# A change to a kernel

A Trainium2 kernel in raw Bass. Each change is traced through the code before it is run; then its result is given, and at the end why.

## The inputs

From the reference program:

~~~python
D_MODEL = 1024
BATCH = 1
SEQ = 512
DEPTH = 1
GRID_W = 64
CTX_LEN = 256
MIX_W = D_MODEL
NA_HEADS = 8
NA_HEAD_DIM = 64
NA_W = NA_HEADS * NA_HEAD_DIM
NA_KH = 8
NA_KW = 16
SGU_GROUPS = 8
SGU_W = MIX_W - NA_W
SGU_GROUP_DIM = SGU_W // SGU_GROUPS
SGU_CHUNK = 128
IN_COLS = 3 * NA_W + 2 * SGU_W
N_GROUPS = 4
EXPERTS_PER_GROUP = 4
N_EXPERTS = N_GROUPS * EXPERTS_PER_GROUP
TOP_K = 2
D_EXPERT = D_MODEL // 2
N_MOD = 6
EPS = 1e-6
DEPTH_2 = 2
D_MIX = D_MODEL
D_CONV = D_MIX // 4
D_LRU = D_MIX // 4
D_ATTN = D_MIX // 2
CONV_KERNEL = 31
LRU_HEADS = 4
LRU_HEAD_DIM = D_LRU // LRU_HEADS
LRU_CONV = 4
LRU_C = 8.0
HEAD_DIM = 64
N_Q_HEADS = D_ATTN // HEAD_DIM
N_KV_HEADS = 2
GQA_REP = N_Q_HEADS // N_KV_HEADS
KV_DIM = N_KV_HEADS * HEAD_DIM
WINDOW = 128
BLOCK = 128
REL_BUCKETS = 32
REL_MAX_DIST = 128
D_FF = 2816
ALPHA = (2.0 * DEPTH_2) ** 0.25
BETA = (8.0 * DEPTH_2) ** -0.25
LN_EPS = 1e-5
D_IN = 2 * D_CONV + 2 * D_LRU + D_ATTN + 2 * KV_DIM
def setup_inputs(seed=0):
    out = dict(first_inputs(seed))
    for name, value in second_inputs(seed + 1).items():
        if name != "x":
            out[name + "_2"] = value
    return out
def setup_inputs(seed=0):
    import zlib
    import numpy as np
    out = dict(_drawn_inputs(seed))
    spreads = {}
    factors = {'q_gain': 8.0,
     'k_gain': 8.0,
     'rpb': 8.0,
     'sgu_ln': 200.0,
     'sgu_b': 200.0,
     'out_gain': 16.587,
     'rg_b': 200.0,
     're_b': 200.0,
     'conv_dw_b_2': 8.0,
     'conv_ln_g_2': 3.138,
     'conv_ln_b_2': 8.0,
     'lru_conv_b_2': 3.857,
     'lru_ba_2': 64.0,
     'lru_bx_2': 31.638,
     'attn_sinks_2': 23.436,
     'rg_w': 2.889,
     're_w': 3.533,
     'w1': 2.746,
     'rel_bias_2': 2.782}
    for name, (base, spread) in spreads.items():
        noise = np.random.default_rng([zlib.crc32(name.encode()), seed]).standard_normal(out[name].shape)
        drawn = base * np.exp(spread * noise) if base else spread * noise
        out[name] = __import__('jax').numpy.asarray(drawn.astype(out[name].dtype))
    for name, factor in factors.items():
        out[name] = (out[name] * factor).astype(out[name].dtype)
    return out
~~~

## The kernel

This version passes the check below. Parts that the changes do not touch are left out, as marked.

~~~python
import concourse.bass as bass
from concourse import mybir
from contextlib import ExitStack
import numpy as np
import math
f32 = mybir.dt.float32
f32r = mybir.dt.float32r
ALU = mybir.AluOpType
ACT = mybir.ActivationFunctionType
AX = mybir.AxisListType
ds = bass.ds
P = 128
SEQ = 512
D = 1024
KC = D // P
TB = SEQ // P
HALF = 512
# ... lines 18 to 27 left out
N_LAYER = 2 * N_FFN + N_MIN + N_MOUT
# ... lines 29 to 32 left out
QH = 8
BAND = 2 * P
# ... lines 35 to 37 left out
DIST = 3 * P
CTX = 256
CB_ = CTX // P
EPS = 1e-6
NCOL = 5
NB_ROWS = 8
GRID = 64
# ... lines 45 to 47 left out
GROUPS, EPG, EXPERTS = 4, 4, 16
D_EXP = 512
MAX_BLOCKS = 23
N_WIN = 4 * 7
AW = 512
AN = D // AW
N_FIRST = N_WIN + 8
class Tile:
    def __init__(self, at, pairs=0):
        self.at, self.pairs, self.slot = at, pairs, at % 2
    def plus(self, n):
        return self.at + n + 2 * self.pairs
    def loads(self):
        return 16 * (self.at // 2 + 1) + 16 * self.pairs
class DistanceRows:
    def __init__(self, nc, sb, sem, A, PS):
        self.nc, self.A, self.PS = nc, A, PS
        self.rows = nc.dram_tensor("dist_rows", [QH, P, DIST], f32, kind="Internal").ap()
# ... lines 66 to 85 stand in the diff
    pass
def shared(nc, ctx):
    S = Shared()
    sb = lambda n, shape, dt=f32: ctx.enter_context(nc.sbuf_tensor(n, shape, dt))
    sem = lambda n: ctx.enter_context(nc.semaphore(n))
    S.xtok = sb("xtok", [P, TB, D])
    S.xT_hi = sb("xT_hi", [P, KC, SEQ], f32r)
    S.xT_lo = sb("xT_lo", [P, KC, SEQ], f32r)
    S.raw = sb("w_raw", [P, 2, D])
    S.whi = sb("w_part_hi", [P, 2, D], f32r)
    S.wlo = sb("w_part_lo", [P, 2, D], f32r)
    S.ident = sb("identity", [P, P])
    S.PS = ctx.enter_context(nc.psum_tensor("PS", [P, 8, 512], f32))
    S.w_loaded = [sem("w_loaded0"), sem("w_loaded1")]
    S.w_hi, S.w_lo, S.w_used = sem("w_hi_ready"), sem("w_lo_ready"), sem("w_used")
    return S
def first_block(nc, ctx0, S, A, stop=None):
    xtok, xT_hi, xT_lo, raw, whi, wlo, ident, PS = S.xtok, S.xT_hi, S.xT_lo, S.raw, S.whi, S.wlo, S.ident, S.PS
# ... lines 104 to 106 left out
    def sem(n):
        own_sems.append(nc.alloc_semaphore(n))
        return own_sems[-1]
    def sb(c, n, shape, dt=f32):
        return c.enter_context(nc.sbuf_tensor(n, shape, dt))
    def load_tile(sp, t, src):
        if t.plus(-1) > 0:
            sp.wait_ge(w_lo, t.plus(-1))
        sp.dma_start(raw[:, t.slot, :].rearrange("p (a n) -> p a n", n=src.shape[-1]), src).then_inc(w_loaded[t.slot], 16)
    def split_hi(t):
        nc.scalar.wait_ge(w_loaded[t.slot], t.loads())
        if t.plus(-1) > 0:
            nc.scalar.wait_ge(w_used, t.plus(-1))
        nc.scalar.activation(whi[:, t.slot, :], raw[:, t.slot, :], ACT.Copy).then_inc(w_hi, 1)
    def split_lo(t):
        nc.vector.wait_ge(w_hi, t.plus(1))
        nc.vector.tensor_tensor(wlo[:, t.slot, :], raw[:, t.slot, :], whi[:, t.slot, :].bitcast(f32), ALU.subtract).then_inc(w_lo, 1)
    def product(out, a, a_at, b, b_at, first, last):
        nc.tensor.matmul(out, a[0][a_at], b[0][b_at], start=first, stop=False)
        nc.tensor.matmul(out, a[0][a_at], b[1][b_at], start=False, stop=False)
        return nc.tensor.matmul(out, a[1][a_at], b[0][b_at], start=False, stop=last)
    W = (whi, wlo)
    XT = (xT_hi, xT_lo)
# ... lines 130 to 158 left out
    turns = [("f", 0, 0), ("f", 1, 1), ("r", 3, shf_new), ("r", 4, scf_new), ("r", 5, gf_new), ("r", 2, ga_row)]
    with nc.Block() as block:
# ... lines 161 to 175 left out
        def _(pool):
            nc.gpsimd.memset(rpad[:, :], 0.0)
            nc.gpsimd.memset(eps6[:, :], EPS)
            pool.drain().then_inc(s_rps, 1)
# ... lines 180 to 205 left out
        def _(dve):
            dve.wait_ge(s_cb, 1)
            nc.vector.tensor_copy(scb[:, :, :], sc2[:, :, 0:1].to_broadcast([P, KC, P])).then_inc(s_scb, 1)
            for n, (kind, sec, dst) in enumerate(turns):
                for h in range(AN):
# ... lines 211 to 222 left out
                    if 0 < i <= 2 * AN:
                        k = i - 1
                        dve.wait_ge(s_mtr, k + 1)
                        at = slice(k % AN * (AW // P), (k % AN + 1) * (AW // P))
# ... lines 227 to 280 left out
    HC = (hc_hi, hc_lo)
    def chunk(i):
        kc, of_ctx = i % KC, i // KC
        src = PS[:, 4 + kc // 2, kc % 2 * CTX:(kc % 2 + 1) * CTX] if of_ctx else PS[:, kc, :]
# ... lines 285 to 287 left out
        src, b, s, (hi, _), full = chunk(i)
# ... lines 289 to 293 left out
        nc.scalar.activation(hi, src, ACT.Identity, bias=b, scale=s).then_inc(hi1, 1)
    def modulate_dve(dve, i):
        src, b, s, (hi, lo), full = chunk(i)
# ... lines 297 to 308 left out
    with nc.Block() as block:
        @block.sync
        def _(sp):
            w_in_tile = lambda n: load_tile(sp, Tile(n), A["w_in"][0, n % 4 * 2 * P:(n % 4 + 1) * 2 * P, cols[n // 4] * HALF:(cols[n // 4] + 1) * HALF].rearrange("(k p) n -> p k n", p=P))
            w_in_tile(0)
            w_in_tile(1)
            sp.dma_start(xn[:, TB:, :], A["ctx"][0].rearrange("(b p) d -> p b d", p=P)).then_inc(s_ctx, 16)
            sp.dma_start(ln_row[:, :], A["sgu_ln"][0].partition_broadcast(P)).then_inc(s_row, 16)
            sp.dma_start(qk_gain[:, :], A["qk_gainT"]).then_inc(s_row, 16)
            for n in range(2, N_WIN):
                w_in_tile(n)
        @block.gpsimd
        def _(pool):
# ... lines 322 to 328 left out
            for up in range(2):
                at = slice(up * GRID, (up + 1) * GRID)
# ... lines 331 to 334 left out
        def _(pe):
# ... lines 336 to 342 left out
            for n in range(N_WIN):
# ... lines 344 to 359 left out
                src, nb = (XT, TB) if g < NCOL else (HC, CB_)
# ... lines 361 to 366 left out
        def _(act):
# ... lines 368 to 379 left out
            for g in range(7):
# ... lines 381 to 396 left out
                d, fn = dst[g]
# ... lines 398 to 478 left out
    with nc.Block() as block:
        @block.sync
        def _(sp):
            sp.dma_start(wsT[:, :, :], A["sgu_wT"]).then_inc(s_w, 16)
            sp.dma_start(bsT[:, :], A["sgu_bT"]).then_inc(s_w, 16)
# ... lines 484 to 503 left out
        def _(act):
            for c in range(4):
                act.wait_ge(tq, 2 * c + 1)
                nc.scalar.activation(qT[:, c, :], PS[:, c, :], ACT.Copy, scale=qk_gain[:, 0:1]).then_inc(ev3, 1)
                act.wait_ge(tq, 2 * c + 2)
                nc.scalar.activation(kT[:, c, 0:SEQ], PS[:, 4 + c, :], ACT.Copy).then_inc(ev3, 1)
            for c in range(4):
                act.wait_ge(tq, 8 + c + 1)
                nc.scalar.activation(kT[:, c, SEQ:], PS[:, c, 0:CTX], ACT.Copy).then_inc(ev3, 1)
# ... lines 513 to 516 left out
            nc.scalar.activation(ssum[:, 0:TB], ssum[:, 0:TB], ACT.Sqrt, bias=eps6[:, 0:1], scale=1.0 / HALF).then_inc(sgr, 1)
        @block.vector
        def _(dve):
            for h in range(8):
                dve.wait_ge(sg, h // 2 * 2 + 2)
                u = ug[:, :, h * HD:(h + 1) * HD]
                nc.vector.scalar_tensor_tensor(u, PS[:, 4 + h // 2, (h % 2) * 256:(h % 2 + 1) * 256].rearrange("p (b d) -> p b d", d=HD), bsT[:, h:h + 1], u, ALU.add, ALU.mult).then_inc(so, 1)
            dve.wait_ge(sgr, 1)
            nc.vector.reciprocal(ssum[:, 0:TB], ssum[:, 0:TB])
            dve.drain()
            for b in range(TB):
                nc.vector.tensor_scalar(ug[:, b, :], ug[:, b, :], ssum[:, b:b + 1], None, ALU.mult)
    att = ExitStack()
# ... lines 530 to 532 left out
    flat_hi, flat_lo = (t[:, :, :].rearrange("p k n -> p (k n)") for t in (xT_hi, xT_lo))
# ... lines 534 to 539 left out
    pT = spare[:, 2 * NK:4 * NK].rearrange("p (s j q) -> p s j q", s=2, q=P)
    mx = sb(att, "row_max1", [P, 2, 2])
    nmx = sb(att, "neg_max1", [P, 2])
    dn = sb(att, "row_sum1", [P, 2, 2])
    rdn = sb(att, "row_inv1", [P, 4])
# ... lines 545 to 551 stand in the diff
        @block.gpsimd
        def _(pool):
# ... lines 554 to 567 stand in the diff
                    ch, p, b, s = unit(w)
                    if w % (2 * TB) == 0:
                        pe.wait_ge(a_st, HPI * c + ch + 1)
                    if w >= 2:
                        pe.wait_ge(a_pr, n + w - 1)
                    h, at = 2 * ch + p, slice(b * P, (b + 1) * P)
# ... lines 574 to 602 left out
        def _(act):
            with act.Fori(0, 4 // HPI) as c:
# ... lines 605 to 617 left out
                for w in range(UNITS):
# ... lines 619 to 622 left out
                    act.wait_ge(a_tr, n + w + 1)
                    if w >= 2:
                        act.wait_ge(a_o, n + w - 1)
                    nc.scalar.activation(pT[:, w % 2, 0:4, :].rearrange("p j q -> p (j q)"), PS[:, 4, :], ACT.Copy).then_inc(a_pt, 1)
# ... lines 627 to 632 stand in the diff
                    for p in range(2):
                        V.tensor_copy(k_hi[own[1 - p], 2 * ch + p, :].unsqueeze(1), kT[own[p], ds(HPI * c + ch, 1), :])
                    dve.wait_ge(a_q, HPI * c + ch + 1)
                    for p in range(2):
                        h, cc = 2 * ch + p, ds(HPI * c + ch, 1)
# ... lines 638 to 659 left out
                def finish(w):
                    ch, p, b, s = unit(w)
                    dve.wait_ge(a_o, n + w + 1)
                    V.tensor_scalar(ona[:, b, ds((2 * (HPI * c + ch) + p) * HD, HD)], PS[:, 6 + s, 0:HD], rdn[:, w % 4:w % 4 + 1], None, ALU.mult).then_inc(a_oo, 1)
# ... lines 664 to 678 left out
    with nc.Block() as block:
        @block.sync
        def _(sp):
            for n in range(8):
                half, kp = n // 4, n % 4
                load_tile(sp, Tile(N_WIN + n), A["w_out"][0, kp * 2 * P:(kp + 1) * 2 * P, half * HALF:(half + 1) * HALF].rearrange("(k p) n -> p k n", p=P))
# ... lines 685 to 731 left out
        def _(pe):
            for i in range(KC):
                kc = (i + 4) % KC
                src = ug if kc >= 4 else ona
# ... lines 736 to 757 left out
    moe = ExitStack()
    hf = sb(moe, "h_ffn", [P, TB, D])
    slots = sb(moe, "slots", [P, 2, TB])
    slot_i = sb(moe, "slot_index", [P, 2, TB], mybir.dt.int32)
# ... lines 762 to 767 stand in the diff
    hfT = sb(rt, "hfT", [P, KC, SEQ])
    rw = sb(rt, "router_w", [P, KC, 20])
    rb = sb(rt, "router_b", [P, 20])
    lower = sb(rt, "before", [P, P])
    ones = sb(rt, "ones_rt", [P, P])
    first4 = sb(rt, "first4", [P, 4])
    jrow = sb(rt, "block_numbers", [P, 24])
    lg = sb(rt, "logits", [P, TB, 20])
# ... lines 776 to 782 stand in the diff
    with nc.Block() as block:
        @block.sync
        def _(sp):
            for k, row in enumerate((shf_row, scf_row)):
                sp.dma_start(row[:, :], late_rows[k, :].partition_broadcast(P)).then_inc(late_loaded, 16)
            for d, n in ((rw[:, :, :], "router_w"), (lower[:, :], "before"), (first4[:, :], "first4"), (jrow[:, :], "jrow")):
                sp.dma_start(d, A[n]).then_inc(q_ld, 16)
# ... lines 790 to 795 stand in the diff
            nc.gpsimd.memset(r16[:, 5, 0, :], 1.0)
            pool.drain().then_inc(q_x, 1)
        @block.scalar
        def _(act):
            for b in range(TB):
                nc.scalar.activation(hfT[:, 2 * b:2 * b + 2, :].rearrange("p a n -> p (a n)"), xtok[:, b, :], ACT.Square, accum_out=ssum[:, b:b + 1])
            act.drain()
            nc.scalar.activation(ssum[:, 0:TB], ssum[:, 0:TB], ACT.Sqrt, bias=eps6[:, 0:1], scale=1.0 / D).then_inc(q_ss, 1)
            for kc in range(0, KC, 2):
                act.wait_ge(q_tr, kc + 1)
                nc.scalar.activation(hfT[:, kc, :], PS[:, kc, :], ACT.Copy).then_inc(q_ev, 1)
            act.wait_ge(q_e1, 1)
            nc.scalar.activation(r4[:, 1, :, :], r4[:, 0, :, :], ACT.Exp).then_inc(q_e2, 1)
            act.wait_ge(q_e1, 2)
            nc.scalar.activation(r1[:, 6, :], r1[:, 5, :], ACT.Exp).then_inc(q_e2, 1)
# ... lines 811 to 834 left out
        def _(dve):
            V = nc.vector
            TT, TS = V.tensor_tensor, V.tensor_scalar
            dr = dve.drain
# ... lines 839 to 845 left out
            for b in range(TB):
                TT(hf[:, b, :], hf[:, b, :], shf_row[:, :], ALU.add).then_inc(q_n, 1)
            for kc in range(1, KC, 2):
                dve.wait_ge(q_tr, kc + 1)
# ... lines 850 to 855 stand in the diff
            b4 = lambda a: a.unsqueeze(2).to_broadcast([P, TB, 4])
            def first_max(src, top, hot, t):
                V.tensor_reduce(top, src, AX.X, ALU.max)
                dr()
# ... lines 860 to 869 left out
            dr().then_inc(q_e1, 1)
# ... lines 871 to 884 left out
            dr().then_inc(q_e1, 1)
# ... lines 886 to 890 left out
            dr().then_inc(q_m, 1)
# ... lines 892 to 896 left out
            dr()
            V.reciprocal(gates[:, 0, :], r1[:, 8, :])
            dr()
            TT(gates[:, 1, :], gates[:, 0, :], r1[:, 6, :], ALU.mult)
# ... lines 901 to 919 stand in the diff
                dr()
# ... lines 921 to 942 stand in the diff
    sl = sb(ex, "silu_e", [P, D_EXP])
    hid = sb(ex, "hidden_e", [P, D_EXP])
# ... lines 945 to 1003 stand in the diff
                pe.wait_ge(e_xs, 16 * n)
# ... lines 1005 to 1110 stand in the diff
            pool.wait_ge(e_all, 1)
# ... lines 1112 to 1127 stand in the diff
                dve.drain()
                V.scalar_tensor_tensor(xtok[:, b, :], yB[:, b, :], gates[:, 1, b:b + 1], xtok[:, b, :], ALU.mult, ALU.add)
    fn.close()
    moe.close()
    ctx.close()
    nc.clear_and_free_semaphores(own_sems)
    nc.all_engine_barrier()
def second_block(nc, ctx, T0, S, A):
    xtok, xT_hi, xT_lo, raw, whi, wlo, ident, PS = S.xtok, S.xT_hi, S.xT_lo, S.raw, S.whi, S.wlo, S.ident, S.PS
    w_loaded, w_hi, w_lo, w_used = S.w_loaded, S.w_hi, S.w_lo, S.w_used
    def sem(n):
        return ctx.enter_context(nc.semaphore(n))
    def sb(c, n, shape, dt=f32):
        return c.enter_context(nc.sbuf_tensor(n, shape, dt))
    def load_tile(sp, t, src):
        sp.wait_ge(w_lo, t.plus(-1))
        sp.dma_start(raw[:, t.slot, :].rearrange("p (a n) -> p a n", n=src.shape[-1]), src).then_inc(w_loaded[t.slot], 16)
    def split_hi(t):
        nc.scalar.wait_ge(w_loaded[t.slot], t.loads())
        nc.scalar.wait_ge(w_used, t.plus(-1))
        nc.scalar.activation(whi[:, t.slot, :], raw[:, t.slot, :], ACT.Copy).then_inc(w_hi, 1)
    def split_lo(t):
        nc.vector.wait_ge(w_hi, t.plus(1))
        nc.vector.tensor_tensor(wlo[:, t.slot, :], raw[:, t.slot, :], whi[:, t.slot, :].bitcast(f32), ALU.subtract).then_inc(w_lo, 1)
    def product(out, a, a_at, b, b_at, first, last):
        nc.tensor.matmul(out, a[0][a_at], b[0][b_at], start=first, stop=False)
        nc.tensor.matmul(out, a[0][a_at], b[1][b_at], start=False, stop=False)
        return nc.tensor.matmul(out, a[1][a_at], b[0][b_at], start=False, stop=last)
    W = (whi, wlo)
    XT = (xT_hi, xT_lo)
# ... lines 1158 to 1166 left out
    def half_sums(bank, h):
        def of(b):
            at = xtok[:, b, h * HALF:(h + 1) * HALF]
# ... lines 1170 to 1227 left out
        def _(pool):
            nc.gpsimd.memset(eps[:, :], LN_EPS)
# ... lines 1230 to 1238 left out
    class Ahead:
        def __init__(self, tiles, src):
            self.tiles, self.src = tiles, src
# ... lines 1242 to 1244 left out
        def hi(self, i):
            if self.tiles:
                split_hi(self.tiles[i])
        def lo(self, i):
            if self.tiles:
                split_lo(self.tiles[i])
    def ffn(j, l, T, T_next):
# ... lines 1252 to 1254 left out
        with ExitStack() as c:
            h_hi = sb(c, f"h_hi{j}", [P, FC, SEQ], f32r)
            h_lo = sb(c, f"h_lo{j}", [P, FC, SEQ], f32r)
            silu = sb(c, f"silu{j}", [P, 2, SEQ])
            hsum = sb(c, f"hsum{j}", [P, 2, SEQ])
            H = (h_hi, h_lo)
            with nc.Block() as block:
# ... lines 1262 to 1316 left out
                def _(dve):
# ... lines 1318 to 1321 left out
                    for kc in range(KC):
                        dve.wait_ge(f["hi_ready"], v * KC + kc + 1)
                        src = PS[:, kc, :] if j == 0 else tmp[:, kc % 2, :]
# ... lines 1325 to 1359 left out
                def _(pool):
                    if j == 1:
                        residual_affine(pool, 3 * l + 2, f["tr_done"], KC * (v + 1))
                        pool.wait_ge(rows_loaded, 96 * (l + 1))
                        pool.wait_ge(odd_normalised, 2 * l + 1)
                        affine(nc.gpsimd, 1)
# ... lines 1366 to 1408 left out
        def _(pool):
            nc.gpsimd.memset(ones_ch[:, :], 1.0 / 256.0)
    def mixer(l, T, T_next):
# ... lines 1412 to 1415 left out
        with ExitStack() as c:
# ... lines 1417 to 1620 left out
            with nc.Block() as block:
                @block.sync
                def _(sp):
                    ahead_out.load(sp)
                @block.gpsimd
                def _(pool):
                    pool.wait_ge(m["tanh_out"], l + 1)
                    nc.gpsimd.tensor_tensor(xc[:, :, :], xc[:, :, :], i_g[:, :, :], ALU.mult)
                    pool.drain()
                    nc.gpsimd.tensor_scalar(i_g[:, :, :], th[:, :, :], 1.0, None, ALU.add).then_inc(m["divisor"], 1)
                @block.tensor
                def _(pe):
                    def scores(u):
                        p, at = u % 2, 2 * (u % 2)
# ... lines 1635 to 1789 left out
                def _(sp):
                    for n in range(2, N_MOUT):
                        load_tile(sp, T(N_MIN + n), mout_src(l, n))
                    ahead.load(sp)
# ... lines 1794 to 1872 left out
    at = np.arange(3 * P)
# ... lines 1874 to 1877 left out
    back = 2 * P - 1 - at
# ... lines 1879 to 1894 left out
    A = {n: g(n) for n in (
        "x", "ctx", "w_ada", "b_ada", "w_in", "rpb", "sgu_ln", "w_out", "rg_b", "re_b", "w1", "w3", "w2", "ffn_w_gate_2", "ffn_w_up_2",
        "ffn_w_down_2", "ln_g_2", "ln_b_2", "lru_wa_2", "lru_wx_2", "w_out_2")}
# ... lines 1898 to 1910 left out
    rows = [g("conv_dw_w_2")] + [g(n)[:, None] for n in ("conv_dw_b_2", "conv_ln_g_2", "conv_ln_b_2")] + [g("lru_conv_w_2")] + [
        g(n)[:, None] for n in ("lru_conv_b_2", "lru_ba_2", "lru_bx_2", "lru_lambda_2")]
# ... lines 1913 to 1917 left out
        S = shared(nc, ctx)
# ... lines 1919 to 1923 left out
            def _(sp):
                sp.dma_start(out[0].rearrange("(b p) d -> p b d", p=P), S.xtok[:, :, :]).then_inc(stored, 16)
                sp.wait_ge(stored, 16)
# ... lines 1927 to 1930 left out
    arrays, A = {}, {}
    for name, a in laid_out(inputs).items():
        arrays["in_" + name] = a
        A[name] = nc.dram_tensor("in_" + name, a.shape, mybir.dt.from_np(a.dtype), kind="ExternalInput").ap()
# ... lines 1935 to 1937 left out
~~~

## The check

Each version is built for the chip and then run in the instruction-level simulator with its race detector on. The run must end, and the outputs must be finite and agree with the reference within bounds. A version can fail by a data race, a semaphore race, a deadlock, NaN or inf, wrong values, a read of memory that it has not written, or a refusal by the build. The simulator fills memory that was never written with NaN and refuses most reads of bytes that still belong to an earlier tile.

## Change 1, to the kernel above

~~~diff
--- before.py
+++ after.py
@@ -66,20 +66,21 @@
         self.bucket_hot, self.relb = sb("bucket_hot", [32, DIST]), sb("relb", [32, QH])
         self.mask, self.by_dist = sb("distance_mask", [QH, DIST]), sb("by_dist", [QH, DIST])
         self.loaded, self.product, self.ready, self.stored = [sem("dist_" + n) for n in ("loaded", "product", "ready", "stored")]
-    def sync(self, sp):
+    def loads(self, sp):
         sp.dma_start(self.bucket_hot[:, :], self.A["bucket_hot"]).then_inc(self.loaded, 16)
         sp.dma_start(self.relb[:, :], self.A["rel_bias_2"]).then_inc(self.loaded, 16)
         sp.dma_start(self.mask[:, :], self.A["distance_mask"]).then_inc(self.loaded, 16)
+    def stores(self, sp):
         sp.wait_ge(self.ready, 1)
         for h in range(QH):
             sp.dma_start(self.rows[h:h + 1, :, :], self.by_dist[h:h + 1, :].unsqueeze(1).to_broadcast([1, P, DIST])).then_inc(self.stored, 16)
         sp.wait_ge(self.stored, 16 * QH)
     def tensor(self, pe):
         pe.wait_ge(self.loaded, 48)
-        self.nc.tensor.matmul(self.PS[0:QH, 0, 0:DIST], self.relb[:, :], self.bucket_hot[:, :], start=True, stop=True).then_inc(self.product, 1)
+        self.nc.tensor.matmul(self.PS[0:QH, 7, 0:DIST], self.relb[:, :], self.bucket_hot[:, :], start=True, stop=True).then_inc(self.product, 1)
     def vector(self, dve):
         dve.wait_ge(self.product, 1)
-        self.nc.vector.tensor_tensor(self.by_dist[:, :], self.PS[0:QH, 0, 0:DIST], self.mask[:, :], ALU.add).then_inc(self.ready, 1)
+        self.nc.vector.tensor_tensor(self.by_dist[:, :], self.PS[0:QH, 7, 0:DIST], self.mask[:, :], ALU.add).then_inc(self.ready, 1)
     def table(self):
         return bass.AP(self.rows.tensor, P - 1, [[DIST - 1, P], [P * DIST, QH], [1, BAND]])
 class Shared:
@@ -545,7 +546,8 @@
     ona = q_tok
     a_q, a_st, a_sc, a_mx, a_pr, a_tr, a_pt, a_ptv, a_o, a_oo = [sem("na_" + n) for n in ("hi_parts", "staged", "scores", "max", "probs", "ptr", "pt", "pt_v", "o", "out")]
     s_z, s_zd = sem("zeros_set"), sem("rows_cleared")
-    MIN_BLOCKS = 2 * SEQ // P
+    MIN_BLOCKS = EXPERTS
+    S.distance_rows = DistanceRows(nc, lambda n, shape: sb(att, n, shape), sem, A, PS)
     def unit(w):
         return w // (2 * TB), w // TB % 2, w % TB, w % 2
     with nc.Block() as block:
@@ -554,14 +556,17 @@
             nc.gpsimd.memset(vs[:, 0:2, :], 0.0).then_inc(s_z, 1)
         @block.sync
         def _(sp):
+            S.distance_rows.loads(sp)
             sp.wait_ge(s_z, 1)
             sp.dma_start(ys[MIN_BLOCKS * P:, :].rearrange("(j p) d -> p j d", p=P),
                          vs[:, 0:2, :].rearrange("p a n -> p (a n)").unsqueeze(1).to_broadcast([P, MAX_BLOCKS - MIN_BLOCKS, D])).then_inc(s_zd, 16)
             sp.dma_start(xs_rows.rearrange("(j p) d -> p j d", p=P),
                          vs[:, 0:2, :].rearrange("p a n -> p (a n)").unsqueeze(1).to_broadcast([P, MAX_BLOCKS + 1, D])).then_inc(s_zd, 16)
+            S.distance_rows.stores(sp)
             sp.wait_ge(s_zd, 32)
         @block.tensor
         def _(pe):
+            S.distance_rows.tensor(pe)
             with pe.Fori(0, 4 // HPI) as c:
                 n = c * UNITS
                 def scores(w):
@@ -627,6 +632,7 @@
         @block.vector
         def _(dve):
             V = nc.vector
+            S.distance_rows.vector(dve)
             with dve.Fori(0, 4 // HPI) as c:
                 n = c * UNITS
                 def lo_parts(ch):
@@ -762,6 +768,18 @@
     gates = sb(moe, "gates", [P, 2, TB])
     gf_row = sb(moe, "gf_row", [P, D])
     plan = sb(moe, "plan", [P, 32], mybir.dt.int32)
+    RAW, PART, FIRST, NT = 12, 6, 8, 12
+    raw_more = sb(moe, "expert_w_raw", [P, RAW - 2, D])
+    e_ld = [sem(f"ex_loaded{k}") for k in range(RAW)]
+    def e_raw(s):
+        s %= RAW
+        return raw_more[:, s, :] if s < RAW - 2 else raw[:, s - RAW + 2, :]
+    def load_up(sp, s, e, n):
+        src = A["w1" if n < 4 else "w3"][0, e, n % 4 * 2 * P:(n % 4 + 1) * 2 * P, :].rearrange("a (k p) n -> p (a k) n", p=P)
+        sp.dma_start(e_raw(s).rearrange("p (a n) -> p a n", n=D_EXP), src).then_inc(e_ld[s % RAW], 16)
+    def load_down(sp, s, e, k):
+        src = A["w2"][0, e, k * P:(k + 1) * P, :].rearrange("a (k p) n -> p (a k) n", p=P)
+        sp.dma_start(e_raw(s).rearrange("p (a n) -> p a n", n=D), src).then_inc(e_ld[s % RAW], 16)
     rt = ExitStack()
     shf_row, scf_row = sb(rt, "shf_row", [P, D]), sb(rt, "scf_row", [P, D])
     late_loaded, gf_loaded = sem("late_rows_loaded"), sem("gf_row_loaded")
@@ -776,7 +794,8 @@
     r4 = sb(rt, "r4", [P, 8, TB, 4])
     r1 = sb(rt, "r1", [P, 12, TB])
     r16 = sb(rt, "r16", [P, 6, TB, 16])
-    cnt = sb(rt, "counts", [P, 8, 16])
+    cnt = sb(rt, "counts", [P, 9, 16])
+    jmore = sb(rt, "block_constants", [P, 2, 24])
     bj = sb(rt, "by_block", [P, 24, 16])
     bjf = sb(rt, "by_block_sum", [P, 32])
     q_ld, q_ss, q_n, q_tr, q_ev, q_lg, q_e1, q_e2, q_m, q_rk, q_x, q_ev_v = [sem("rt_" + n) for n in ("loaded", "root", "norm", "tr", "evac", "logits", "exp1", "exp2", "mask", "rank", "in", "evac_v")]
@@ -790,6 +809,10 @@
             sp.dma_start(rb[:, 0:4], A["rg_b"][0].partition_broadcast(P)).then_inc(q_ld, 16)
             sp.dma_start(gf_row[:, :], late_rows[2, :].partition_broadcast(P)).then_inc(gf_loaded, 16)
             sp.dma_start(rb[:, 4:20], A["re_b"][0].rearrange("g e -> (g e)").partition_broadcast(P)).then_inc(q_ld, 16)
+            for n in range(FIRST):
+                load_up(sp, n, slice(0, 1), n)
+            for n in range(RAW - FIRST):
+                load_up(sp, FIRST + n, slice(1, 2), n)
         @block.gpsimd
         def _(pool):
             nc.gpsimd.memset(ones[:, :], 1.0)
@@ -850,6 +873,9 @@
                 V.tensor_copy(hfT[:, kc, :], PS[:, kc, :]).then_inc(q_ev_v, 1)
             dve.wait_ge(q_x, 1)
             dve.wait_ge(q_ld, 96)
+            TS(cnt[:, 8, :], jrow[:, 0:16], float(P), None, ALU.mult)
+            TS(jmore[:, 0, :], jrow[:, :], -float(EXPERTS), None, ALU.add)
+            V.scalar_tensor_tensor(jmore[:, 1, :], jrow[:, :], float(EXPERTS), jrow[:, :], ALU.is_lt, ALU.mult)
             dve.wait_ge(q_lg, 1)
             TT(lg[:, :, :], PS[:, 0:TB, 0:20], rb[:, :].unsqueeze(1).to_broadcast([P, TB, 20]), ALU.add)
             dr()
@@ -901,19 +927,26 @@
             dve.wait_ge(q_rk, 1)
             V.tensor_copy(cnt[:, 0, :], PS[:, 0, 0:16])
             dr()
-            for k in range(4):
+            for k in range(1, 4):
                 TS(cnt[:, 1 + k, :], cnt[:, 0, :], float(P * k), None, ALU.is_gt)
-            dr()
-            for k in range(1, 4):
-                TT(cnt[:, 1, :], cnt[:, 1, :], cnt[:, 1 + k, :], ALU.add)
-                dr()
+            TS(r16[:, 4, :, :], PS[:, 4:8, 0:16], float(P), None, ALU.is_ge)
+            TT(r16[:, 3, :, :], PS[:, 4:8, 0:16], cnt[:, 8, :].unsqueeze(1).to_broadcast([P, TB, 16]), ALU.add)
+            dr()
+            TT(cnt[:, 1, :], cnt[:, 2, :], cnt[:, 3, :], ALU.add)
+            dr()
+            TT(cnt[:, 1, :], cnt[:, 1, :], cnt[:, 4, :], ALU.add)
+            dr()
             V.tensor_tensor_scan(cnt[:, 5, :], r16[:, 5, 0, :], cnt[:, 1, :], 0.0, ALU.mult, ALU.add)
             dr()
             TT(cnt[:, 6, :], cnt[:, 5, :], cnt[:, 1, :], ALU.subtract)
             dr()
-            TS(cnt[:, 6, :], cnt[:, 6, :], float(P), None, ALU.mult)
-            dr()
-            TT(r16[:, 3, :, :], PS[:, 4:8, 0:16], cnt[:, 6, :].unsqueeze(1).to_broadcast([P, TB, 16]), ALU.add)
+            TT(cnt[:, 6, :], cnt[:, 6, :], jrow[:, 0:16], ALU.subtract)
+            dr()
+            TS(cnt[:, 7, :], cnt[:, 6, :], float(EXPERTS - 1), float(P), ALU.add, ALU.mult)
+            dr()
+            TT(r16[:, 4, :, :], r16[:, 4, :, :], cnt[:, 7, :].unsqueeze(1).to_broadcast([P, TB, 16]), ALU.mult)
+            dr()
+            TT(r16[:, 3, :, :], r16[:, 3, :, :], r16[:, 4, :, :], ALU.add)
             dr()
             for k in range(2):
                 TT(r16[:, 4, :, :], r16[:, 3, :, :], r16[:, k, :, :], ALU.mult)
@@ -921,22 +954,28 @@
                 V.tensor_reduce(slots[:, k, :], r16[:, 4, :, :], AX.X, ALU.add)
                 dr()
             V.tensor_copy(slot_i[:, :, :], slots[:, :, :])
-            TT(bj[:, :, :], cnt[:, 5, :].unsqueeze(1).to_broadcast([P, 24, 16]), jrow[:, :].unsqueeze(2).to_broadcast([P, 24, 16]), ALU.is_le)
+            TT(bj[:, :, :], cnt[:, 5, :].unsqueeze(1).to_broadcast([P, 24, 16]), jmore[:, 0, :].unsqueeze(2).to_broadcast([P, 24, 16]), ALU.is_le)
             dr()
             V.tensor_reduce(bjf[:, 0:24], bj[:, :, :], AX.X, ALU.add)
             dr()
+            V.scalar_tensor_tensor(bjf[:, 0:24], bjf[:, 0:24], float(EXPERTS - 1), jmore[:, 1, :], ALU.min, ALU.add)
+            TS(bjf[:, 24:25], cnt[:, 5, 15:16], float(EXPERTS), None, ALU.add)
+            TS(bjf[:, 25:26], cnt[:, 5, 15:16], float(EXPERTS - 1), None, ALU.add)
+            TS(bjf[:, 26:27], cnt[:, 5, 15:16], float(EXPERTS - 2), None, ALU.add)
+            dr()
             TS(bjf[:, 0:24], bjf[:, 0:24], float(EXPERTS - 1), None, ALU.min)
-            V.tensor_copy(bjf[:, 24:25], cnt[:, 5, 15:16])
-            dr()
-            V.tensor_copy(plan[:, 0:25], bjf[:, 0:25])
+            dr()
+            V.tensor_copy(plan[:, 0:27], bjf[:, 0:27])
             dve.wait_ge(gf_loaded, 16)
     rt.close()
     ex = ExitStack()
-    ER, NT = 6, 12
     KE = D_EXP // P
-    e_raw = sb(ex, "expert_w_raw", [P, ER, D])
-    e_whi = sb(ex, "expert_w_hi", [P, ER, D], f32r)
-    e_wlo = sb(ex, "expert_w_lo", [P, ER, D], f32r)
+    flat_hi, flat_lo = (t[:, :, :].rearrange("p k n -> p (k n)").rearrange("p (s n) -> p s n", n=D) for t in (xT_hi, xT_lo))
+    def part(flat, more, s):
+        s %= PART
+        return flat[:, s, :] if s < 4 else more[:, s - 4, :]
+    e_whi = lambda s: part(flat_hi, whi, s)
+    e_wlo = lambda s: part(flat_lo, wlo, s)
     xs_tok = sb(ex, "slot_tokens", [P, D])
     xs_hi = sb(ex, "rows_T_hi", [P, KC, P], f32r)
     xs_lo = sb(ex, "rows_T_lo", [P, KC, P], f32r)
@@ -945,59 +984,84 @@
     hT_hi = sb(ex, "hidden_T_hi", [P, KE, P], f32r)
     hT_lo = sb(ex, "hidden_T_lo", [P, KE, P], f32r)
     yb = sb(ex, "y_buf", [P, D])
-    EW, XS, HT = (e_whi, e_wlo), (xs_hi, xs_lo), (hT_hi, hT_lo)
-    e_ld = [sem(f"ex_loaded{k}") for k in range(ER)]
-    e_hi, e_ld_v, e_ld_p, e_used, e_sc, e_xs, e_xt, e_xh, e_xl, e_sl, e_hd, e_tr, e_hh, e_hl, e_y, e_st, e_all = [
+    XS, HT = (xs_hi, xs_lo), (hT_hi, hT_lo)
+    e_hi, e_lo_v, e_lo_p, e_used, e_sc, e_xs, e_xt, e_xh, e_xl, e_sl, e_hd, e_tr, e_hh, e_hl, e_y, e_st, e_all = [
         sem("ex_" + n) for n in ("hi", "lo_vector", "lo_gpsimd", "used", "rows_scattered", "rows_loaded", "rows_tr", "rows_hi", "rows_lo", "silu", "hid", "tr",
                                  "hT_hi", "hT_lo", "y", "store", "all_stored")]
-    V_TILES = [n for n in range(NT) if n % 3 != 2]
-    P_TILES = [n for n in range(NT) if n % 3 == 2]
-    def wait_lo(engine, j, n):
-        if n in V_TILES:
-            engine.wait_ge(e_ld_v, len(V_TILES) * j + V_TILES.index(n) + 1)
-        else:
-            engine.wait_ge(e_ld_p, len(P_TILES) * j + P_TILES.index(n) + 1)
-    def expert_lo(wait, op, j, n, done):
-        wait(e_hi, NT * j + n + 1)
-        op(e_wlo[:, n % ER, :], e_raw[:, n % ER, :], e_whi[:, n % ER, :].bitcast(f32), ALU.subtract).then_inc(done, 1)
+    V_FIRST, P_FIRST = [0, 1, 3, 4, 6, 7], [2, 5]
+    V_TILES, P_TILES = [0, 1, 3, 4, 6, 7, 9, 10], [2, 5, 8, 11]
+    class At:
+        def __init__(self, j, n, back=0, turns=None):
+            self.first = isinstance(j, int) and j == back
+            self.n = n
+            self.slot = n if self.first else FIRST + n
+            turns = turns if turns is not None else 0 if self.first else j - (1 + back)
+            v, p = (V_FIRST, P_FIRST) if self.first else (V_TILES, P_TILES)
+            self.on_vector = n in v
+            done = n + 1 if self.first else FIRST + n + 1
+            lows = v.index(n) + 1 if self.on_vector else p.index(n) + 1
+            if not self.first:
+                lows += len(V_FIRST) if self.on_vector else len(P_FIRST)
+            self.done = turns * NT + done
+            self.free = turns * NT + (done - PART)
+            self.loads = turns * 16 + 16 * (self.slot // RAW + 1)
+            self.lows = turns * len(V_TILES if self.on_vector else P_TILES) + lows
+    def tail(engine):
+        near, last = [engine.value_load(plan[0:1, at:at + 1], min_val=EXPERTS - 2, max_val=MAX_BLOCKS) for at in (26, 25)]
+        return lambda n: At(None, n, turns=near), lambda n: At(None, n, turns=last), last
+    def wait_lo(engine, t):
+        engine.wait_ge(e_lo_v if t.on_vector else e_lo_p, t.lows)
+    def expert_lo(wait, op, t, done):
+        wait(e_hi, t.done)
+        op(e_wlo(t.slot), e_raw(t.slot), e_whi(t.slot).bitcast(f32), ALU.subtract).then_inc(done, 1)
     with nc.Block() as block:
         @block.sync
         def _(sp):
             def rows(j):
                 sp.dma_start(xs_tok[:, :], xs_rows[ds(j * P, P), :]).then_inc(e_xs, 16)
-            def turn(j, first):
-                e = sp.value_load(plan[0:1, j:j + 1] if first else plan[0:1, ds(j, 1)], min_val=0, max_val=EXPERTS - 1)
-                for n in range(NT):
-                    if first and n == ER:
-                        sp.wait_ge(e_sc, 16 * 2 * TB)
-                        rows(0)
-                        sp.wait_ge(e_xt, 1)
-                        rows(1)
-                    if not first and n == 0:
-                        sp.wait_ge(e_xt, j + 1)
-                        rows(j + 1)
-                    if n >= ER:
-                        wait_lo(sp, j, n - ER)
-                    elif not first:
-                        wait_lo(sp, j - 1, n + ER)
-                    if n < 8:
-                        src = A["w1" if n < 4 else "w3"][0, ds(e, 1), n % 4 * 2 * P:(n % 4 + 1) * 2 * P, :].rearrange("a (k p) n -> p (a k) n", p=P)
-                    else:
-                        src = A["w2"][0, ds(e, 1), (n - 8) * P:(n - 7) * P, :].rearrange("a (k p) n -> p (a k) n", p=P)
-                    sp.dma_start(e_raw[:, n % ER, :].rearrange("p (a n) -> p a n", n=src.shape[-1]), src).then_inc(e_ld[n % ER], 16)
-            n_blocks = sp.value_load(plan[0:1, 24:25], min_val=8, max_val=MAX_BLOCKS)
-            turn(0, True)
-            with sp.Fori(1, n_blocks) as j:
-                turn(j, False)
+            n_blocks = sp.value_load(plan[0:1, 24:25], min_val=EXPERTS, max_val=MAX_BLOCKS)
+            Near, Last, before_last = tail(sp)
+            sp.wait_ge(e_sc, 16 * 2 * TB)
+            rows(0)
+            for n in range(RAW - FIRST, FIRST):
+                wait_lo(sp, At(0, n - RAW + FIRST))
+                load_up(sp, FIRST + n, slice(1, 2), n)
+            sp.wait_ge(e_xt, 1)
+            rows(1)
+            for k in range(4):
+                wait_lo(sp, At(0, k + 4))
+                load_down(sp, FIRST + 8 + k, slice(0, 1), k)
+            with sp.Fori(2, n_blocks) as j:
+                e = sp.value_load(plan[0:1, ds(j, 1)], min_val=0, max_val=EXPERTS - 1)
+                for n in range(8):
+                    wait_lo(sp, At(j, n, 1))
+                    load_up(sp, FIRST + n, ds(e, 1), n)
+                    if n == 3:
+                        sp.wait_ge(e_xt, j)
+                        rows(j)
+                e = sp.value_load(plan[0:1, ds(j - 1, 1)], min_val=0, max_val=EXPERTS - 1)
+                for k in range(4):
+                    wait_lo(sp, At(j, 8 + k, 1))
+                    load_down(sp, FIRST + 8 + k, ds(e, 1), k)
+            sp.wait_ge(e_xt, n_blocks)
+            rows(n_blocks)
+            e = sp.value_load(plan[0:1, ds(n_blocks - 1, 1)], min_val=0, max_val=EXPERTS - 1)
+            for k in range(4):
+                wait_lo(sp, Near(k))
+                load_down(sp, FIRST + k, ds(e, 1), k)
         @block.gpsimd
         def _(pool):
             for k in range(2):
                 for b in range(TB):
                     nc.gpsimd.indirect_dma_start(out=xs_rows[:, :], out_offset=bass.IndirectOffsetOnAxis(ap=slot_i[:, k, b:b + 1], axis=0), in_=hf[:, b, :], in_offset=None).then_inc(e_sc, 16)
-            n_blocks = pool.value_load(plan[0:1, 24:25], min_val=8, max_val=MAX_BLOCKS)
-            with pool.Fori(0, n_blocks) as j:
+            n_blocks = pool.value_load(plan[0:1, 24:25], min_val=EXPERTS, max_val=MAX_BLOCKS)
+            Near, Last, before_last = tail(pool)
+            for n in P_FIRST:
+                expert_lo(pool.wait_ge, nc.gpsimd.tensor_tensor, At(0, n), e_lo_p)
+            with pool.Fori(1, n_blocks) as j:
                 for n in P_TILES:
-                    expert_lo(pool.wait_ge, nc.gpsimd.tensor_tensor, j, n, e_ld_p)
+                    expert_lo(pool.wait_ge, nc.gpsimd.tensor_tensor, At(j, n), e_lo_p)
+            expert_lo(pool.wait_ge, nc.gpsimd.tensor_tensor, Last(2), e_lo_p)
         @block.tensor
         def _(pe):
             def rows_T(n):
@@ -1005,106 +1069,165 @@
                 for kc in range(KC):
                     last = nc.tensor.transpose(PS[:, kc // 4, (kc % 4) * P:(kc % 4 + 1) * P], xs_tok[:, kc * P:(kc + 1) * P], ident[:, :])
                 last.then_inc(e_xt, 1)
-            def turn(j, first):
-                pe.wait_ge(e_xh, j + 1)
+            def up(t):
+                n = t.n
+                wait_lo(pe, t)
+                for kk in range(2):
+                    kc = n % 4 * 2 + kk
+                    last = product(PS[:, 2 + n // 4, :], XS, (slice(None), kc), (e_whi(t.slot), e_wlo(t.slot)), (slice(None), slice(kk * D_EXP, (kk + 1) * D_EXP)), kc == 0, kc == KC - 1)
+                last.then_inc(e_used, 1)
+            def down(t, k):
+                wait_lo(pe, t)
+                for h in range(2):
+                    last = product(PS[:, 6 + h, :], HT, (slice(None), k), (e_whi(t.slot), e_wlo(t.slot)), (slice(None), slice(h * HALF, (h + 1) * HALF)), k == 0, k == KE - 1)
+                last.then_inc(e_used, 1)
+            def hidden_T(n):
+                for k in range(KE):
+                    last = nc.tensor.transpose(PS[:, 4, k * P:(k + 1) * P], hid[:, k * P:(k + 1) * P], ident[:, :])
+                last.then_inc(e_tr, 1)
+            n_blocks = pe.value_load(plan[0:1, 24:25], min_val=EXPERTS, max_val=MAX_BLOCKS)
+            Near, Last, before_last = tail(pe)
+            rows_T(1)
+            pe.wait_ge(e_xl, 1)
+            for n in range(FIRST):
+                up(At(0, n))
+                if n == 5:
+                    rows_T(2)
+            with pe.Fori(1, n_blocks) as j:
+                pe.wait_ge(e_hd, j + 1)
                 pe.wait_ge(e_xl, j + 1)
                 for n in range(8):
-                    wait_lo(pe, j, n)
-                    for kk in range(2):
-                        kc = n % 4 * 2 + kk
-                        last = product(PS[:, 2 + n // 4, :], XS, (slice(None), kc), EW, (slice(None), n % ER, slice(kk * D_EXP, (kk + 1) * D_EXP)), kc == 0, kc == KC - 1)
-                    last.then_inc(e_used, 1)
-                rows_T(j + 2)
-                pe.wait_ge(e_hd, j + 1)
+                    up(At(j, n))
+                    if n == 0:
+                        hidden_T(j)
+                    if n == 5:
+                        rows_T(j + 2)
+                pe.wait_ge(e_hl, j)
+                pe.wait_ge(e_y, j)
                 for k in range(KE):
-                    last = nc.tensor.transpose(PS[:, 2, k * P:(k + 1) * P], hid[:, k * P:(k + 1) * P], ident[:, :])
-                last.then_inc(e_tr, 1)
-                pe.wait_ge(e_hh, j + 1)
-                pe.wait_ge(e_hl, j + 1)
-                if not first:
-                    pe.wait_ge(e_y, j)
-                for k in range(KE):
-                    wait_lo(pe, j, 8 + k)
-                    for h in range(2):
-                        last = product(PS[:, 6 + h, :], HT, (slice(None), k), EW, (slice(None), (8 + k) % ER, slice(h * HALF, (h + 1) * HALF)), k == 0, k == KE - 1)
-                    last.then_inc(e_used, 1)
-            n_blocks = pe.value_load(plan[0:1, 24:25], min_val=8, max_val=MAX_BLOCKS)
-            rows_T(1)
-            turn(0, True)
-            with pe.Fori(1, n_blocks) as j:
-                turn(j, False)
+                    down(At(j, 8 + k), k)
+            pe.wait_ge(e_hd, n_blocks + 1)
+            hidden_T(n_blocks)
+            pe.wait_ge(e_hl, n_blocks)
+            pe.wait_ge(e_y, n_blocks)
+            for k in range(KE):
+                down(Last(k), k)
         @block.scalar
         def _(act):
             def store(n):
-                act.wait_ge(e_y, n)
+                act.wait_ge(e_y, n + 1)
                 act.dma_start(ys[ds(n * P - P, P), :], yb[:, :]).then_inc(e_st, 16)
-            def hi(j, n, first):
-                act.wait_ge(e_ld[n % ER], 32 * j + 16 * (n // ER) + 16)
-                if n >= ER or not first:
-                    act.wait_ge(e_used, NT * j + n - ER + 1)
-                nc.scalar.activation(e_whi[:, n % ER, :], e_raw[:, n % ER, :], ACT.Copy).then_inc(e_hi, 1)
+            def hi(t):
+                act.wait_ge(e_ld[t.slot % RAW], t.loads)
+                if not (t.first and t.n < PART):
+                    act.wait_ge(e_used, t.free)
+                nc.scalar.activation(e_whi(t.slot), e_raw(t.slot), ACT.Copy).then_inc(e_hi, 1)
             def rows_hi(n):
                 act.wait_ge(e_xt, n)
                 nc.scalar.activation(xs_hi[:, :, :].rearrange("p k n -> p (k n)"), PS[:, 0:2, :].rearrange("p a n -> p (a n)"), ACT.Copy).then_inc(e_xh, 1)
+            def hidden_hi(n):
+                act.wait_ge(e_tr, n)
+                nc.scalar.activation(hT_hi[:, :, :].rearrange("p k n -> p (k n)"), PS[:, 4, :], ACT.Copy).then_inc(e_hh, 1)
+            def silu(n, t):
+                act.wait_ge(e_used, t.done)
+                act.wait_ge(e_hd, n)
+                nc.scalar.activation(sl[:, :], PS[:, 2, :], ACT.Silu).then_inc(e_sl, 1)
+            n_blocks = act.value_load(plan[0:1, 24:25], min_val=EXPERTS, max_val=MAX_BLOCKS)
+            Near, Last, before_last = tail(act)
+            for n in range(PART):
+                hi(At(0, n))
+            rows_hi(1)
+            for n in range(PART, FIRST):
+                hi(At(0, n))
             def turn(j, first):
-                for n in range(ER):
-                    hi(j, n, first)
+                hi(At(j, 0))
+                hi(At(j, 1))
+                if first:
+                    silu(1, At(0, 3))
+                    for n in range(2, 5):
+                        hi(At(j, n))
+                act.wait_ge(e_used, At(j, 7, 1).done)
+                rows_hi(j + 1)
+                for n in range(5 if first else 2, 7):
+                    hi(At(j, n))
+                hidden_hi(j)
                 if not first:
-                    store(j)
-                for n in range(ER, ER + 3):
-                    hi(j, n, first)
-                act.wait_ge(e_used, NT * j + 4)
-                nc.scalar.activation(sl[:, :], PS[:, 2, :], ACT.Silu).then_inc(e_sl, 1)
-                for n in range(ER + 3, NT):
-                    hi(j, n, first)
-                rows_hi(j + 2)
-                act.wait_ge(e_tr, j + 1)
-                nc.scalar.activation(hT_hi[:, :, :].rearrange("p k n -> p (k n)"), PS[:, 2, :], ACT.Copy).then_inc(e_hh, 1)
-            n_blocks = act.value_load(plan[0:1, 24:25], min_val=8, max_val=MAX_BLOCKS)
-            rows_hi(1)
-            turn(0, True)
-            with act.Fori(1, n_blocks) as j:
+                    store(j - 1)
+                for n in range(7, 10):
+                    hi(At(j, n))
+                silu(j + 1, At(j, 3))
+                hi(At(j, 10))
+                hi(At(j, 11))
+            turn(1, True)
+            with act.Fori(2, n_blocks) as j:
                 turn(j, False)
+            for k in range(4):
+                hi(Last(k))
+            hidden_hi(n_blocks)
+            store(before_last)
             store(n_blocks)
             act.wait_ge(e_st, 16 * n_blocks + 16)
             act.sem_inc(e_all, 1)
         @block.vector
         def _(dve):
             V = nc.vector
+            def lo(t):
+                expert_lo(dve.wait_ge, V.tensor_tensor, t, e_lo_v)
             def rows_lo(n):
                 dve.wait_ge(e_xh, n)
                 V.tensor_tensor(xs_lo[:, :, :].rearrange("p k n -> p (k n)"), PS[:, 0:2, :].rearrange("p a n -> p (a n)"), xs_hi[:, :, :].rearrange("p k n -> p (k n)").bitcast(f32), ALU.subtract).then_inc(e_xl, 1)
-            def gated(n):
-                dve.wait_ge(e_used, NT * n)
+            def gated(n, done):
+                dve.wait_ge(e_used, done)
                 dve.wait_ge(e_st, 16 * n)
                 V.tensor_tensor(yb[:, :], PS[:, 6:8, :].rearrange("p a n -> p (a n)"), gf_row[:, :], ALU.mult).then_inc(e_y, 1)
+            def hidden(n, t):
+                dve.wait_ge(e_sl, n)
+                dve.wait_ge(e_used, t.done)
+                V.tensor_tensor(hid[:, :], sl[:, :], PS[:, 3, :], ALU.mult).then_inc(e_hd, 1)
+            def hidden_lo(n):
+                dve.wait_ge(e_hh, n)
+                V.tensor_tensor(hT_lo[:, :, :].rearrange("p k n -> p (k n)"), PS[:, 4, :], hT_hi[:, :, :].rearrange("p k n -> p (k n)").bitcast(f32), ALU.subtract).then_inc(e_hl, 1)
+            V.sem_inc(e_st, 16)
+            V.sem_inc(e_y, 1)
+            V.sem_inc(e_hd, 1)
+            n_blocks = dve.value_load(plan[0:1, 24:25], min_val=EXPERTS, max_val=MAX_BLOCKS)
+            Near, Last, before_last = tail(dve)
+            for n in V_FIRST[:4]:
+                lo(At(0, n))
+            rows_lo(1)
+            for n in V_FIRST[4:]:
+                lo(At(0, n))
             def turn(j, first):
-                for n in V_TILES[:4]:
-                    expert_lo(dve.wait_ge, V.tensor_tensor, j, n, e_ld_v)
+                lo(At(j, 0))
+                lo(At(j, 1))
+                if first:
+                    lo(At(j, 3))
+                    lo(At(j, 4))
+                hidden(j, At(j, 7, 1))
+                rows_lo(j + 1)
                 if not first:
-                    gated(j)
-                for n in V_TILES[4:7]:
-                    expert_lo(dve.wait_ge, V.tensor_tensor, j, n, e_ld_v)
-                dve.wait_ge(e_sl, j + 1)
-                dve.wait_ge(e_used, NT * j + 8)
-                V.tensor_tensor(hid[:, :], sl[:, :], PS[:, 3, :], ALU.mult).then_inc(e_hd, 1)
-                expert_lo(dve.wait_ge, V.tensor_tensor, j, V_TILES[7], e_ld_v)
-                dve.wait_ge(e_hh, j + 1)
-                V.tensor_tensor(hT_lo[:, :, :].rearrange("p k n -> p (k n)"), PS[:, 2, :], hT_hi[:, :, :].rearrange("p k n -> p (k n)").bitcast(f32), ALU.subtract).then_inc(e_hl, 1)
-                rows_lo(j + 2)
-            V.sem_inc(e_st, 16)
-            n_blocks = dve.value_load(plan[0:1, 24:25], min_val=8, max_val=MAX_BLOCKS)
-            rows_lo(1)
-            turn(0, True)
-            with dve.Fori(1, n_blocks) as j:
+                    lo(At(j, 3))
+                    lo(At(j, 4))
+                    gated(j - 1, At(j, 11, 1).done)
+                lo(At(j, 6))
+                hidden_lo(j)
+                for n in (7, 9, 10):
+                    lo(At(j, n))
+            turn(1, True)
+            with dve.Fori(2, n_blocks) as j:
                 turn(j, False)
-            gated(n_blocks)
+            lo(Last(0))
+            lo(Last(1))
+            hidden(n_blocks, Near(7))
+            lo(Last(3))
+            gated(before_last, Near(11).done)
+            hidden_lo(n_blocks)
+            gated(n_blocks, Last(3).done)
     ex.close()
     fn = ExitStack()
     yA = sb(fn, "y_first", [P, TB, D])
     yB = sb(fn, "y_second", [P, TB, D])
     s_ga = [sem(f"y_rows{b}") for b in range(TB)]
-    S.distance_rows = DistanceRows(nc, lambda n, shape: sb(fn, n, shape), sem, A, PS)
     with nc.Block() as block:
         @block.gpsimd
         def _(pool):
@@ -1112,16 +1235,9 @@
             for b in range(TB):
                 for k, d in ((0, yA), (1, yB)):
                     nc.gpsimd.indirect_dma_start(out=d[:, b, :], out_offset=None, in_=ys[:, :], in_offset=bass.IndirectOffsetOnAxis(ap=slot_i[:, k, b:b + 1], axis=0)).then_inc(s_ga[b], 16)
-        @block.sync
-        def _(sp):
-            S.distance_rows.sync(sp)
-        @block.tensor
-        def _(pe):
-            S.distance_rows.tensor(pe)
         @block.vector
         def _(dve):
             V = nc.vector
-            S.distance_rows.vector(dve)
             for b in range(TB):
                 dve.wait_ge(s_ga[b], 32)
                 V.scalar_tensor_tensor(xtok[:, b, :], yA[:, b, :], gates[:, 0, b:b + 1], xtok[:, b, :], ALU.mult, ALU.add)
~~~

### Trace

1. Hunks in order.
- `DistanceRows`: `sync` is split into `loads` and `stores`, and PSUM bank 0 becomes bank 7.
- Attention setup: `MIN_BLOCKS` goes from 8 to 16, and the distance tiles move into `att`.
- Attention block: SP, PE and DVE get the distance calls, PE and DVE ahead of their loops.
- `moe`: `raw_more` (10 x 4 KiB), 12 semaphores `e_ld`, and helpers `e_raw`, `load_up`, `load_down`.
- Router: `cnt` has 9 rows, `jmore` is new, 12 weight loads are issued, and there is a new slot and plan computation with `plan[24:27]`.
- Experts: hi/lo parts live in `xT_hi/xT_lo` plus `whi/wlo`, ring 6. Raw ring is 12. The down product of block j-1 runs in turn j. Hidden transposes go to bank 4.
- Final block: the distance calls are removed.

2. Distance rows. SP issues three loads (48) and PE waits `loaded, 48`. DVE adds the mask after `product` and increments `ready`. SP then stores and waits 16*8 = 128. SP's earlier `wait_ge(s_z, 1)` depends only on Pool, so there is no cycle. Operands: fp32 matmul, K=32, M=8, N=384 in one bank, and the DVE add has one PSUM input. Both are legal.

3. Can PE write bank 7 (`PS[:, 6 + s, ...]`, s=1 at w=1) while DVE still reads the table there? PE waits `a_st >= 1` at w=0. The distance add stands first in the DVE program, and DVE's staging follows it. The increment line of `a_st` is left out, but the printed DVE code builds `k_hi` after waiting `a_q`, so staging sits on DVE. That orders the read first. The tiles add 1536*3 + 32 bytes to `att`, whose total cannot be formed.

4. Slot arithmetic. An expert holds at most 512 tokens, so its overflow blocks are (c>128)+(c>256)+(c>384), which is rows 2, 3, 4 of `cnt` summed into row 1. Row 6 is the exclusive sum s. For rank r<128 the slot is r+128e. For r>=128 the code adds (s-e+15)*128, giving r+128(15+s) = 128(16+s)+(r-128). Correct. Eight overflows need at least 1032 assignments and only 1024 exist, so at most 7 occur and 23 blocks suffice. Each dependent pair has a `dr()` between; `jmore` and `cnt[8]` are written after `q_ld 96` and read after later drains.

5. Plan. For j<16, `jmore[0]` is negative, so the count is 0 and `jmore[1]`=j gives expert j. For j>=16 the count of inclusive sums <= j-16 names the overflow expert, plus 0. The final min keeps 15. Columns 24, 25, 26 hold nb, nb-1, nb-2; the smallest is 14, matching `min_val=EXPERTS - 2`. `plan[:, 0:27]` covers every later read.

6. Early loads. Slots 0..7 take expert 0's up tiles and slots 8..11 take expert 1's first four. Slots 10 and 11 are `raw[:, 0]` and `raw[:, 1]`, last used for `w_out` in an earlier block. Source `[1,256,512]` becomes `[128,2,512]`, and the down source `[1,128,1024]` becomes `[128,1,1024]`; both fit 1024 columns. `raw_more` belongs to `moe`, so `rt.close()` leaves it alone. With xtok, xT, raw, parts and ident at 72.5 KiB, `moe` about 60 and `rt` about 30, the printed tiles are far from the limit; the old expert phase was larger.

7. Counters. Turn 0 has 8 tiles and later turns 12.
- At(1,0): slot 8, done 9, free 3, loads 16, V lows 7.
- At(1,4): slot 12 (raw 0), done 13, free 7, loads 32.
- At(2,0): done 21, free 15, loads 32.
- Last(0): turns nb-1, done 12(nb-1)+9. The tiles before it number 8+12(nb-1), so it agrees.

V counts 6 then 8 per turn; P counts 2 then 4. The tail adds V 0, 1, 3 and P 2, matching both programs. 12 mod 6 = 0 keeps the part slots fixed.

8. Raw reuse. SP reloads raw 0..3 after At(0,0..3) and raw 4..7 after At(0,4..7). In iteration j it waits for At(j,n,1), which is turn j-1 tile n in the same slot. After the loop Near(k) guards raw 8+k. The lo waits `e_hi`, so ACT's read is covered too. Part reuse: `wait_ge(e_used, t.free)` holds ACT, and the lo follows ACT.

9. Could rows be overwritten early? `rows(j)` waits `e_xt >= j`. PE's `rows_T(j + 2)` writes banks 0-1 after `e_xl >= j+1`, when both readers are done. `xs_hi` is rewritten only after At(j,7,1).done, i.e. 8 for j=1 and 16 for j=2. The last fetch is block nb <= 23, inside the 24 cleared blocks of `xs_rows`.

10. Hidden path. DVE seeds `e_hd`=1. `silu(1)` passes at used 4, `hidden(1)` at used 8 makes `e_hd` 2, and PE turn 1 waits for 2 before rewriting banks 2 and 3. `hid` is rewritten after used tile 7 of turn j-1, past the previous `hidden_T`. Bank 4 is rewritten only after `e_hl >= j-1` was met in the previous turn. `hT_hi` is rewritten after `e_tr j`, which follows the previous downs in PE order; the Trainium skill states that matmuls complete in program order.

11. Output. `e_y` and `e_st` are seeded with 1 and 16. PE turn j waits `e_y >= j`, meaning gated(j-1) has emptied banks 6-7. gated(2) waits `e_st` 32, the first store. The final wait 16*nb+16 counts nb stores plus the seed. The seeds come from DVE ahead of its own increments, and `store(1)` follows `e_y` 2, so no increment competes.

12. Cycle search, turn 1. ACT hi(1,4) needs used 7. PE passes `rows_T(2)` because SP issues `rows(1)` after loading slots 12..15. Used 8 frees silu/hidden/rows, then PE does up(1,0), `hidden_T(1)`. ACT hi(1,6) needs used 9, which is up(1,0). PE's `rows_T(3)` needs `rows(2)`, which needs only lows (1,0..3). hi(1,11) needs used 14. Middle turn 2: hi(2,2..5) need downs 17..20, held by `e_hl 1` and `e_y 1`, both met; hi(2,6) needs up(2,0), held by `e_hd 3` and `e_xl 3`, which DVE gives before lo(2,3). gated(1) needs used 20. None of these closes a loop.

13. Tail. ACT needs used up to turn nb-1's down 9 for Last(3). PE gets there after gated(nb-2). Then DVE hidden(nb), lo(Last(3)), gated(nb-1) after Near(11), needing nb-2 stores, all issued. ACT's `hidden_hi(nb)` feeds `hidden_lo(nb)`, PE finishes, gated(nb) needs store(nb-1), which ACT issues. The run ends.

14. Weighing. No fault was found on the printed lines. The riskiest new access is the sharing of bank 2 and `sl` across overlapped blocks, closed by `pe.wait_ge(e_hd, j + 1)` and `act.wait_ge(e_hd, n)`. Remaining doubt lies in the unseen `att` space and in the hidden PE lines of attention. The forecast is that this version passes.

Verdict before the run: it passes the check (chance of passing: 84 in 100).

### Result

The version passed the check. It also gave the right result on a Trainium2 chip.

## Why change 1 passed

A near version failed with a data race:

~~~text
RaceCondition: Single-core race (core 0)
READ(counts) without proper synchronization with prior op WRITE(counts) which is DVE instruction #498, but this READ is only synchronized with DVE instructions through #497.
Prior Instruction I-3616 : DVE TensorScalarPtr out=[dt.float32@counts_set+32:[[144, 128], [1, 16]]] in=[dt.float32@counts_set:[[144, 128], [1, 16]], 128] op0=AluOpType.is_gt reverse0=False op1=AluOpType.bypass reverse1=False apply_transpose=False is_tensor_scalar_addr=False is_scalar_tensor_tensor=False is_tensor_tensor_scan=False negate_second_output=False 
[cut]
~~~

From that version to this one:

~~~diff
--- before.py
+++ after.py
@@ -932,4 +932,5 @@
             TS(r16[:, 4, :, :], PS[:, 4:8, 0:16], float(P), None, ALU.is_ge)
             TT(r16[:, 3, :, :], PS[:, 4:8, 0:16], cnt[:, 8, :].unsqueeze(1).to_broadcast([P, TB, 16]), ALU.add)
+            dr()
             TT(cnt[:, 1, :], cnt[:, 2, :], cnt[:, 3, :], ALU.add)
             dr()
~~~

The easy place to break is the block count in `cnt`. `TS(cnt[:, 1 + k, :], ...)` for k = 1 to 3 writes rows 2, 3 and 4; then `TT(cnt[:, 1, :], cnt[:, 2, :], cnt[:, 3, :], ALU.add)` reads rows 2 and 3 on the same engine. The `dr()` after the two `r16` operations orders them.

The near version lacks only that `dr()`. Its message names the prior write at `counts_set+32` with scalar 128: row 2 of rows of 16, so k = 1, DVE instruction #498, while the read is synchronized only through #497. The reader's instruction is cut off; likely it is that `TT`, the first later read of row 2. The other lines are the same in both versions.

The deciding rule is the checker's, from the message: program order on DVE does not order a read after a write. The Trainium skill's VectorE page likewise says a same-engine read-after-write is unsafe, yet it measured that one intervening DVE operation removed the stale read. Here four operations stand between the row 2 write and the `TT`, and three after the row 3 write. The message and that measurement therefore differ on how much is enough; no run of the near version on a chip is shown. In the earlier kernel a plain `dr()` followed the four comparisons.

The trace in hindsight. The forecast was right. Step 4 decided it with "Each dependent pair has a `dr()` between", but it did not single out rows 2 and 3, and step 14 ranked bank 2 and `sl` riskiest.

Step 4 is false in "Eight overflows need at least 1032 assignments". Three experts with 3, 3 and 2 overflow blocks need 385 + 385 + 257 = 1027; that still exceeds 1024, so at most 7 holds.

Step 3 is false in "the printed DVE code builds `k_hi` after waiting `a_q`": the printed `V.tensor_copy(k_hi[...], ...)` stands before `dve.wait_ge(a_q, HPI * c + ch + 1)`. It is still on DVE and after the distance add, which is what the step needs.

Step 12 is loose in two places. `silu(1, At(0, 3))` needs used 4, not 8, as step 10 has it, and `rows(2)` also waits `e_xt` 2, which `rows_T(2)` has already given. Neither closes a loop.

Step 3 rested on the left-out increment of `a_st`, and the `att` space total was not formed. The pass settles that the build fits and that the checker accepts the bank 7 order.

To carry over. When a chain of small VectorE operations is regrouped so that several writes share one drain, check for each later read that a drain stands after its last writer, even where unrelated operations lie between.
